# A change to a kernel

A Trainium2 kernel in raw Bass for eight cores. Each change is traced through the code before it is run; then its result is given, and at the end why.

## The inputs

From the reference program:

~~~python
D_MODEL = 1024
BATCH = 8
SEQ = 4096
DEPTH = 1
CHUNK = 64
SUB = 16
N_SUB = CHUNK // SUB
HG_DK = 128
HG_HEADS = D_MODEL // HG_DK
HG_DV = D_MODEL // HG_HEADS
HG_WIDTH = HG_HEADS * HG_DK
HG_VWIDTH = HG_HEADS * HG_DV
CONV_WIDTH = D_MODEL
CONV_TAPS = 31
FFN_HIDDEN = -(-8 * D_MODEL // (3 * 256)) * 256
DEEPNORM_ALPHA = (2 * DEPTH) ** 0.25
DEEPNORM_BETA = (8 * DEPTH) ** -0.25
LN_EPS = 1e-5
IN_WIDTH = 2 * HG_WIDTH + 2 * HG_VWIDTH + 2 * CONV_WIDTH + 2 * D_MODEL
IN_SPLITS = [HG_WIDTH,
             2 * HG_WIDTH,
             2 * HG_WIDTH + HG_VWIDTH,
             2 * HG_WIDTH + 2 * HG_VWIDTH,
             2 * HG_WIDTH + 2 * HG_VWIDTH + CONV_WIDTH,
             2 * HG_WIDTH + 2 * HG_VWIDTH + 2 * CONV_WIDTH,
             2 * HG_WIDTH + 2 * HG_VWIDTH + 2 * CONV_WIDTH + D_MODEL]
kernel_name = "hgrn2_conformer_conv_gated_hybrid"
def setup_inputs(seed: int = 0) -> dict:
    key = jax.random.key(seed)
    ks = jax.random.split(key, 20)
    f32 = jnp.float32
    def nrm(k, shape, scale):
        return jax.random.normal(k, shape, f32) * scale
    return {
        "x": jax.random.normal(ks[0], (BATCH, SEQ, D_MODEL), f32),
        "w_in": nrm(ks[1], (DEPTH, D_MODEL, IN_WIDTH), D_MODEL ** -0.5),
        "lb_param": nrm(ks[2], (DEPTH + 1, HG_WIDTH), 0.1),
        "hg_norm_g": 1.0 + nrm(ks[3], (DEPTH, HG_DV), 0.01),
        "w_hg_out": nrm(ks[4], (DEPTH, HG_VWIDTH, D_MODEL), HG_VWIDTH ** -0.5),
        "conv_w": nrm(ks[5], (DEPTH, CONV_TAPS, CONV_WIDTH), CONV_TAPS ** -0.5),
        "conv_b": nrm(ks[6], (DEPTH, CONV_WIDTH), 0.01),
        "conv_ln_g": 1.0 + nrm(ks[7], (DEPTH, CONV_WIDTH), 0.01),
        "conv_ln_b": nrm(ks[8], (DEPTH, CONV_WIDTH), 0.01),
        "w_conv_out": nrm(ks[9], (DEPTH, CONV_WIDTH, D_MODEL), CONV_WIDTH ** -0.5),
        "w_out": nrm(ks[10], (DEPTH, D_MODEL, D_MODEL), D_MODEL ** -0.5 * DEEPNORM_BETA),
        "ln1_g": 1.0 + nrm(ks[11], (DEPTH, D_MODEL), 0.01),
        "ln1_b": nrm(ks[12], (DEPTH, D_MODEL), 0.01),
        "w_ffn_in": nrm(ks[13], (DEPTH, D_MODEL, 2 * FFN_HIDDEN), D_MODEL ** -0.5),
        "w_ffn_out": nrm(ks[14], (DEPTH, FFN_HIDDEN, D_MODEL), FFN_HIDDEN ** -0.5 * DEEPNORM_BETA),
        "ln2_g": 1.0 + nrm(ks[15], (DEPTH, D_MODEL), 0.01),
        "ln2_b": nrm(ks[16], (DEPTH, D_MODEL), 0.01),
    }
~~~

## The kernel

This version passes the check below. Parts that the changes do not touch are left out, as marked.

~~~python
import numpy as np
from contextlib import ExitStack
import concourse.bass as bass
import concourse.mybir as mybir
from concourse.bass_utils import run_bass_kernel_spmd
F32 = mybir.dt.float32
BF16 = mybir.dt.bfloat16
AF = mybir.ActivationFunctionType
ALU = mybir.AluOpType
D = 1024
NH = 8
FFN = 2816
NJJ = FFN // 128
TAPS = 31
IN_W = 8192
ALPHA = 2.0 ** 0.25
LN_EPS = 1e-5
RMS_EPS = LN_EPS * 128.0
N_CORES = 8
SEQ = 4096
TS = 512
NST = SEQ // TS
GRAN = 256
ACT_SETS = {AF.Tanh: "A", AF.Silu: "A", AF.Ln: "B", AF.Exp: "B", AF.Sigmoid: "C"}
XLAT = 0.40
ACT_PEN = 2.6
ACT_HOLD = 0.0
DMA_RATE = 220000.0
class Prog:
    ENGS = ("pe", "act", "dve", "pool", "sp")
    SAME_SYNC = ("act", "dve", "pool")
    def __init__(self):
        self.ops = []
        self.lastw = {}
        self.readers = {}
        self.dsem_count = {}
        self.dsem_last = {}
        self.epoch = 0
    def add(self, eng, fn, reads=(), writes=(), dsem=None, dur=0.3, lat=0.0, tbl=None, nbytes=0, after=()):
        i = len(self.ops)
        deps = set(after)
        for r in reads:
            w = self.lastw.get(r)
            if w is not None:
                deps.add(w)
        for w_ in writes:
            lw = self.lastw.get(w_)
            if lw is not None:
                deps.add(lw)
            deps.update(self.readers.get(w_, ()))
        for r in reads:
            self.readers.setdefault(r, []).append(i)
        for w_ in writes:
            self.lastw[w_] = i
            self.readers[w_] = []
        deps.discard(i)
        op = dict(eng=eng, fn=fn, deps=deps, dsem=dsem, sig=False, dval=None, ep=self.epoch,
                  dur=dur, lat=lat, tbl=tbl, nbytes=nbytes)
        if dsem is not None:
            if dsem in self.dsem_last:
                deps.add(self.dsem_last[dsem])
            self.dsem_last[dsem] = i
            self.dsem_count[dsem] = self.dsem_count.get(dsem, 0) + 16
            op["dval"] = self.dsem_count[dsem]
        self.ops.append(op)
        return i
    def list_schedule(self):
        ops = self.ops
        n = len(ops)
        body = [i for i in range(n) if ops[i]["fn"] is not None]
        tailops = [i for i in range(n) if ops[i]["fn"] is None]
        succ = [[] for _ in range(n)]
        indeg = [0] * n
        for i in body:
            for d in ops[i]["deps"]:
                succ[d].append(i)
                indeg[i] += 1
        blev = [0.0] * n
        for i in reversed(body):
            m = 0.0
            for j in succ[i]:
                if blev[j] > m:
                    m = blev[j]
            op = ops[i]
            blev[i] = m + op["dur"] + op["lat"] + op["nbytes"] / DMA_RATE
        ready_t = [0.0] * n
        finish = [0.0] * n
        eng_free = {e: 0.0 for e in self.ENGS}
        dma_free = 0.0
        cur_tbl = None
        ready = {e: [] for e in self.ENGS}
        for i in body:
            if indeg[i] == 0:
                ready[ops[i]["eng"]].append(i)
        order = []
        left = len(body)
        while left:
            best = None
            for e in self.ENGS:
                lst = ready[e]
                if not lst:
                    continue
                if e == "act":
                    t_e = max(eng_free[e], min([ready_t[i] + (
                        ACT_HOLD if ops[i]["tbl"] not in (None, cur_tbl) else 0.0) for i in lst]))
                else:
                    t_e = max(eng_free[e], min([ready_t[i] for i in lst]))
                if best is None or t_e < best[0]:
                    best = (t_e, e)
            t_e, e = best
            lst = ready[e]
            cands = [i for i in lst if ready_t[i] <= t_e + 1e-9]
            if e == "act":
                now = [i for i in cands if ops[i]["tbl"] in (None, cur_tbl)]
                cands = now or cands
                i = max(cands, key=lambda q: (blev[q] - (ACT_PEN if (ops[q]["tbl"] not in (None, cur_tbl)) else 0.0), -q))
            else:
                i = max(cands, key=lambda q: (blev[q], -q))
            lst.remove(i)
            op = ops[i]
            dur = op["dur"]
            if e == "act" and op["tbl"] is not None and op["tbl"] != cur_tbl:
                dur += 1.3
                cur_tbl = op["tbl"]
            eng_free[e] = t_e + dur
            if op["dsem"] is not None:
                dma_free = max(dma_free, t_e + dur) + op["nbytes"] / DMA_RATE
                finish[i] = dma_free + op["lat"]
            else:
                finish[i] = t_e + dur + op["lat"]
            order.append(i)
            left -= 1
            for j in succ[i]:
                indeg[j] -= 1
                lat = 0.0 if ops[j]["eng"] == e and op["dsem"] is None else XLAT
                if finish[i] + lat > ready_t[j]:
                    ready_t[j] = finish[i] + lat
                if indeg[j] == 0:
                    ready[ops[j]["eng"]].append(j)
        order += tailops
        remap = {old: new for new, old in enumerate(order)}
        newops = [ops[i] for i in order]
        for op in newops:
            op["deps"] = {remap[d] for d in op["deps"]}
        self.ops = newops
        self.est_makespan = max(finish) if finish else 0.0
    def finalize(self):
        ops = self.ops
        for op in ops:
            keep = set()
            latest = {}
            for d in op["deps"]:
                dop = ops[d]
                if dop["dsem"] is not None:
                    keep.add(d)
                elif dop["eng"] != op["eng"] or op["eng"] in self.SAME_SYNC:
                    if d > latest.get(dop["eng"], -1):
                        latest[dop["eng"]] = d
            for d in latest.values():
                ops[d]["sig"] = True
                keep.add(d)
            op["deps"] = keep
        cnt = {}
        for op in ops:
            if op["dsem"] is None and op["sig"]:
                k = (op["eng"], op["ep"])
                cnt[k] = cnt.get(k, 0) + 1
                op["sval"] = cnt[k]
        self.max_sval = max(cnt.values()) if cnt else 0
        waited = {e: {} for e in self.ENGS}
        for op in ops:
            need = {}
            for d in op["deps"]:
                dop = ops[d]
                if dop["dsem"] is not None:
# ... lines 176 to 182 left out
            for key, val in need.items():
                if val > w.get(key, 0):
                    w[key] = val
                    waits.append((key, val))
            op["waits"] = waits
    def emit(self, block, esems, dsems):
        handles = {"pe": block.tensor, "act": block.scalar, "dve": block.vector,
                   "pool": block.gpsimd, "sp": block.sync}
        for ename in self.ENGS:
# ... lines 192 to 194 left out
            def body(eng, myops=myops, ename=ename):
                for op in myops:
                    for (kind, k), val in op["waits"]:
                        eng.wait_ge(dsems[k] if kind == "d" else esems[k], val)
                    if op["fn"] is None:
                        continue
                    inst = op["fn"](eng)
                    if op["dsem"] is not None:
                        inst.then_inc(dsems[op["dsem"]], 16)
                    elif op["sig"]:
                        inst.then_inc(esems[(ename, op["ep"])], 1)
            handles[ename](body)
class V:
    def __init__(self, ap, k):
        self.ap = ap
        self.k = k
    def r(self, pat, **kw):
        return V(self.ap.rearrange(pat, **kw), self.k)
    def bc(self, axis, shape):
        return V(self.ap.unsqueeze(axis).broadcast_to(shape), self.k)
class Tl:
    def __init__(self, nc, name, base, off, shape, dt):
        assert off % GRAN == 0
        self.esz = 4 if dt == F32 else 2
        n = 1
        for s in shape:
            n *= s
        self.bytes = n * self.esz
        self.off = off
        self.h = nc.alloc_sbuf_tensor_at("sb_" + name, [128] + list(shape), dt, offset=base + off)
        self.idx = np.arange(n).reshape(shape)
        self.cache = {}
    def __getitem__(self, sl):
        if not isinstance(sl, tuple):
            sl = (sl,)
        tag = str(sl)
        if tag not in self.cache:
            e = (self.off + self.idx[sl].ravel() * self.esz) // GRAN
            self.cache[tag] = [("m", int(g)) for g in np.unique(e)]
        return V(self.h[(slice(None),) + sl], self.cache[tag])
    def all(self):
        return self[tuple(slice(None) for _ in self.idx.shape)]
def fsz(ap):
    n = 1
    for d in ap.shape[1:]:
        n *= d
    return n
NPP = 64
NCST = 128 + 4 + TS
def build_nc():
    nc = bass.Bass("TRN2", target_bir_lowering=False)
    def din(name, shape):
        return nc.dram_tensor(name, shape, F32, kind="ExternalInput").ap()
    x_d = din("x", [SEQ, D])
    xt_d = din("xt", [NST, 128, 8 * TS])
    w1_d = din("w1", [NH, 6, 128, 1024])
    tp_d = din("tp", [8, 4, 128, 2048])
    wm_d = din("wm", [8, 128, 4 * 1024])
    wo_d = din("w_out", [D, D])
    f1_d = din("wf1", [NJJ, 128, 2048])
    f2_d = din("w_ffn_out", [FFN, D])
    pp_d = din("pp", [128, NPP])
    lnp_d = din("lnp", [128, 4, D])
    cst_d = din("cst", [128, NCST])
    out_d = nc.dram_tensor("out", [SEQ, D], F32, kind="ExternalOutput").ap()
    yD = nc.dram_tensor("yD", [8, 128, SEQ], F32, kind="Internal").ap()
    onD = nc.dram_tensor("onD", [128, NH, SEQ], BF16, kind="Internal").ap()
    mxD = nc.dram_tensor("mxD", [NST, 128, 8, TS], BF16, kind="Internal").ap()
    f1D = nc.dram_tensor("f1D", [NJJ, 128, 2048], BF16, kind="Internal").ap()
    P = Prog()
    es = ExitStack()
    with es:
        base = (nc.sbuf_base + 255) // 256 * 256
        room = nc.sbuf_usable_end - base
        K = 1024
        def tile(name, off, shape, dt):
            t = Tl(nc, name, base, int(off), shape, dt)
            assert t.off + t.bytes <= room, (name, t.off + t.bytes, room)
            return t
        class Bump:
            def __init__(self, at, end):
                self.at, self.end = int(at), int(end)
            def __call__(self, name, shape, dt):
                t = tile(name, self.at, shape, dt)
                self.at += (t.bytes + GRAN - 1) // GRAN * GRAN
                assert self.at <= self.end, (name, self.at, self.end)
                return t
        top = room // GRAN * GRAN
        c = Bump(0, 7 * K)
        identB = c("identB", [128], BF16)
        ones128 = c("ones128", [128], BF16)
        ones1024 = c("ones1024", [128], BF16)
        cst = c("cst", [NCST], F32)
        pp = c("pp", [NPP], F32)
        lbt = c("lbt", [4, NH], F32)
        st6 = [c(f"st{i}", [12], F32) for i in range(2)]
        mvs = [c(f"mv{i}", [2], F32) for i in range(2)]
        lgs = [c(f"lg{i}", [1], F32) for i in range(2)]
        rss = [c(f"rs{i}", [1], F32) for i in range(2)]
        mask = cst[0:128]
        e_rms = cst[128:129]
        e_ln = cst[129:130]
        e_ln4 = cst[130:131]
        scanmask = cst[132:132 + TS]
        xT = tile("xT", 7 * K, [NST, 8, TS], BF16)
        b = Bump(71 * K, top)
        NW = 10
        Wr = [b(f"W{i}", [8, 128], BF16) for i in range(NW)]
        Tp = [b(f"Tp{i}", [8, 2, 128], BF16) for i in range(4)]
        U2 = b("U2", [129, 32], BF16)
        Y2 = b("Y2", [32, 128], F32)
        YT = [b(f"YT{i}", [1024], F32) for i in range(4)]
        conv_end = b.at
        F = [[b(f"F{i}_{p}", [TS], F32) for i in range(4)] for p in range(2)]
# ... lines 309 to 324 left out
        NY = 11
# ... lines 326 to 332 left out
        un = [b2(f"un{i}", [8, TS], BF16) for i in range(2)]
        on = b2("on", [8, TS], BF16)
        wj = [tile(f"wj{i}", 71 * K + i * 8 * K, [4, 8, 128], BF16) for i in range(2)]
        b2 = Bump(conv_end, top)
        wj += [b2(f"wj{i}", [4, 8, 128], BF16) for i in range(2, 8)]
        mix = [b2(f"mix{i}", [TS], BF16) for i in range(4)]
        sab = [[b2(f"sab{i}_{q}", [TS], F32) for q in range(2)] for i in range(2)]
        wout = tile("wout", 7 * K, [8, D], BF16)
        wf2 = tile("wf2", 23 * K, [NJJ, D], BF16)
        lnt = tile("lnt", 71 * K, [4, D], F32)
        R = [tile(f"R{i}", Tp[0].off + i * 4 * K, [D], F32) for i in range(4)]
        mxi = [tile(f"mxi{i}", Tp[0].off + 16 * K + i * 8 * K, [8, TS], BF16) for i in range(2)]
        NF = 6
        f1r = [tile(f"f1r{i}", Tp[0].off + 32 * K + i * 4 * K, [2, 8, 128], BF16) for i in range(NF)]
        b3 = Bump(conv_end, top)
        actb = b3("actb", [NJJ, TS], BF16)
        hT = [b3(f"hT{i}", [8, TS], BF16) for i in range(2)]
        R += [b3(f"R{i}", [D], F32) for i in range(4, 8)]
        hb = [b3(f"hb{i}", [D], BF16) for i in range(2)]
        sg3 = [tile(f"sg{i}", 67 * K + i * 2 * K, [TS], F32) for i in range(2)]
        sg3 += [tile(f"sg{i}", 83 * K + i * 2 * K, [TS], F32) for i in range(2, 4)]
        psb = [es.enter_context(nc.psum_tensor(f"psb{i}", [128, 512], F32)) for i in range(8)]
        NEP = 8
        esems = {(e, ep): es.enter_context(nc.semaphore(f"s_{e}_{ep}"))
                 for e in ("pe", "act", "dve", "pool") for ep in range(NEP)}
        block = es.enter_context(nc.Block())
        def ks(*vs):
            out = []
            for v in vs:
                out += v.k
            return out
        def mm(out, lhsT, rhs, start, stop):
            o, l, r = out.ap, lhsT.ap, rhs.ap
            return P.add("pe", lambda e: e.matmul(o, lhsT=l, rhs=r, start=start, stop=stop), ks(lhsT, rhs), out.k,
                         dur=max(60, fsz(r)) / 2400.0 + 0.003, lat=0.15)
        def tr(out, in_):
            o, i, d = out.ap, in_.ap, identB.all().ap
            P.add("pe", lambda e: e.transpose(o, i, d), ks(in_, identB.all()), out.k, dur=0.06, lat=0.15)
        def act(out, in_, func, scale=None, bias=None):
            kw = {}
            rd = list(in_.k)
            ptr = 0
            for nm, v in (("scale", scale), ("bias", bias)):
                if v is None:
                    continue
                if isinstance(v, V):
                    kw[nm] = v.ap
                    rd += v.k
                    ptr += 1
                else:
                    kw[nm] = v
            o, i = out.ap, in_.ap
            return P.add("act", lambda e: e.activation(out=o, in_=i, func=func, **kw), rd, out.k,
                         dur=0.19 + fsz(o) / 1200.0 + 0.09 * ptr, tbl=ACT_SETS.get(func))
        def edur(eng, n, rate):
            return 0.16 + n / 960.0 / rate if eng == "dve" else 0.2 + n * 2.2 / 1200.0
        def tt(out, a, b_, op, eng="dve", rate=1.0):
            o, x, y = out.ap, a.ap, b_.ap
            return P.add(eng, lambda e: e.tensor_tensor(out=o, in0=x, in1=y, op=op), ks(a, b_), out.k,
                         dur=edur(eng, fsz(o), rate))
        def ts(out, a, s1, s2, op0, op1, eng="dve", rate=1.4):
            rd = list(a.k)
            sc = []
            for s in (s1, s2):
                if isinstance(s, V):
                    rd += s.k
                    sc.append(s.ap)
                else:
                    sc.append(s)
            o, x = out.ap, a.ap
            return P.add(eng, lambda e: e.tensor_scalar(out=o, in0=x, scalar1=sc[0], scalar2=sc[1], op0=op0, op1=op1),
                         rd, out.k, dur=(edur(eng, fsz(o), rate) if eng == "dve" else 0.2 + fsz(o) * 1.2 / 1200.0))
        def stt(out, a, s, b_, op0, op1, after=()):
            rd = ks(a, b_)
            if isinstance(s, V):
                rd += s.k
                sv = s.ap
            else:
                sv = s
            o, x, y = out.ap, a.ap, b_.ap
            return P.add("dve", lambda e: e.scalar_tensor_tensor(out=o, in0=x, scalar=sv, in1=y, op0=op0, op1=op1),
                         rd, out.k, dur=0.19 + fsz(o) / 960.0, after=after)
        def cp(out, in_, eng="dve", rate=1.0):
            if eng == "act":
                return act(out, in_, AF.Copy)
            o, i = out.ap, in_.ap
            return P.add(eng, lambda e: e.tensor_copy(out=o, in_=i), in_.k, out.k,
                         dur=(edur(eng, fsz(o), rate) if eng == "dve" else 0.2 + fsz(o) * 1.2 / 1200.0))
        def memset(out, val, eng="dve"):
            o = out.ap
            return P.add(eng, lambda e: e.memset(o, val), [], out.k, dur=0.1 + fsz(o) / 960.0)
        def vtr(out, in_):
            o, i = out.ap, in_.ap
            return P.add("dve", lambda e: e.transpose(out=o, in_=i), in_.k, out.k, dur=0.16 + fsz(o) / 960.0)
        dnames = []
        def dma(eng, out, in_, reads, writes, dsem, nbytes, after=()):
            if dsem not in dnames:
                dnames.append(dsem)
            return P.add(eng, lambda e: e.dma_start(out=out, in_=in_), reads, writes, dsem=dsem,
                         dur=(0.9 if eng == "pool" else 0.08), lat=2.0, nbytes=nbytes, after=after)
        def load(t, src, dsem, nbytes, cast=False, reads=(), after=()):
            return dma("pool" if cast else "sp", t.ap, src, list(reads), t.k, dsem, nbytes, after)
        ps_free = list(range(8))
        def newps():
            assert ps_free, "out of PSUM banks"
            i = ps_free.pop(0)
            return i
        def relps(*ids):
            for i in ids:
                assert i not in ps_free
                ps_free.append(i)
        def pv(i, a=0, z=512):
            return V(psb[i][:, a:z], [("ps", i)])
        def pv3(i, n):
            return V(psb[i][:].rearrange("p (a b) -> p a b", a=n), [("ps", i)])
        ctr = {}
        def ring(lst, name):
            i = ctr.get(name, 0)
            ctr[name] = i + 1
            return lst[i % len(lst)], i % len(lst)
        load(cst.all(), cst_d, "c0", 128 * NCST * 4)
        load(pp.all(), pp_d, "c1", 128 * NPP * 4)
        def wload(h, q):
            t, i = ring(Wr, "W")
            load(t.all(), w1_d[h, q].rearrange("p (k n) -> p k n", k=8), f"w{i}", 128 * 4096, cast=True)
            return t
        Wh = {}
        def xload(t, pieces):
            n = 8 // pieces
            for i in range(pieces):
                src = xt_d[t].rearrange("p (k n) -> p k n", k=8)[:, i * n:(i + 1) * n, :]
                load(xT[t, i * n:(i + 1) * n, :], src, f"x{t}_{i}", 128 * n * TS * 4, cast=True)
        Wh[("h", 0)] = [wload(0, 0)]
        xload(0, 4)
        Wh[("h", 0)] += [wload(0, q) for q in (1, 2, 3)]
        Wh[("g", 0)] = [wload(0, q) for q in (4, 5)]
        for t in range(1, NST):
            xload(t, 1)
        one = sgl[0]
        memset(one[0:128], 1.0 / 128.0)
        cp(ones128.all(), one[0:128])
        memset(one[128:256], 1.0 / 1024.0)
        cp(ones1024.all(), one[128:256])
        idf = sgl[1]
        memset(idf.all(), 0.0)
        memset(U2[0, :], 0.0)
        memset(Tb[0][0, :], 0.0)
        from_cst = V(cst.h[:, 0:128], cst[0:128].k)
        up = one[256:384]
        cp(up, from_cst)
        tt(idf[1:128], V(cst.h[:, 1:128], mask.k), V(cst.h[:, 0:127], mask.k), ALU.subtract)
        cp(idf[0:1], V(cst.h[:, 0:1], mask.k))
        cp(identB.all(), idf[0:128])
        lb0, lb1 = pp[0:8], pp[8:16]
        gn = pp[16:17]
        tt(lbt[3, :], lb0, lb1, ALU.subtract)
        act(lbt[0, :], lbt[3, :], AF.Sigmoid)
        ts(lbt[1, :], lbt[0, :], -0.5, 0.5, ALU.mult, ALU.add)
        ts(lbt[2, :], lbt[0, :], 0.5, -0.5, ALU.mult, ALU.add)
        ts(lbt[3, :], lbt[0, :], 0.5, 0.5, ALU.mult, ALU.add)
        def cbv(j):
            return pp[24 + j:25 + j]
        def cgv(j):
            return pp[32 + j:33 + j]
        def cbbv(j):
            return pp[40 + j:41 + j]
        last_pe = [0]
        def front(s):
            h, t = divmod(s, 8)
            p = s % 2
            if t == 0 and ("h", h) not in Wh:
                Wh[("h", h)] = [wload(h, q) for q in range(4)]
            wq, wf, wo, wi = Wh[("h", h)]
            F0, F1, F2, F3 = F[p]
            for (w, dst, fn) in ((wf, F1, AF.Tanh), (wq, F0, AF.Silu), (wo, og[p], AF.Silu)):
# ... lines 508 to 629 left out
        def conv(j):
# ... lines 631 to 641 left out
            for q4 in range(4):
# ... lines 643 to 646 left out
                yield
        def merged(gens):
            gens = list(gens)
            while gens:
                for g in list(gens):
                    try:
                        next(g)
                    except StopIteration:
                        gens.remove(g)
                        continue
                    yield
        def run(gens):
            for _ in merged(gens):
                pass
        def chain(*gens):
            for g in gens:
                yield from g
        def cast_f1(i, after):
            dma("pool", f1D[i], f1_d[i], [], [("f1D", i)], f"cf{i % 4}", 128 * 12288, after=[after])
        def lnconv(t):
# ... lines 667 to 694 left out
        def wmload(j):
            load(wj[j].all(), wm_d[j].rearrange("p (s k n) -> p s k n", s=4, k=8), f"wm{j}", 128 * 16384, cast=True)
        def onload(t):
            load(on.all(), onD[:, :, t * TS:(t + 1) * TS], "onl", 128 * 8192, reads=[("onD", t, h) for h in range(8)])
        def merge_tile(t):
# ... lines 700 to 719 left out
        P.epoch = 0
# ... lines 721 to 724 left out
        for s in range(64):
# ... lines 726 to 731 left out
            while gk < want:
                gg.append(glu(gk))
                gk += 1
                if gk % 8 == 0:
                    gg.append(conv(gk // 8 - 1))
            if gg:
                gens.append(chain(*gg))
            if s == 57:
                gens.append(lnconv(0))
            if s >= 8 and s % 2 == 0 and ncast < NJJ:
                cast_f1(ncast, last_pe[0])
                ncast += 1
            run(gens)
            if s == 62:
                wmload(0)
                wmload(1)
        while ncast < NJJ:
            cast_f1(ncast, last_pe[0])
            ncast += 1
        onload(0)
        for j in range(2, 8):
            wmload(j)
        for t in range(NST):
            P.epoch = 4 if t < 4 else 5
            gens = [merge_tile(t)]
            if t + 1 < NST:
                gens.append(lnconv(t + 1))
            if t == 2:
                load(wout.all(), wo_d.rearrange("(k p) n -> p k n", p=128), "wo", 128 * 32768, cast=True)
            if t >= 3:
                a, z = 4 * t - 12, 4 * t - 8
                load(wf2[a:z, :], f2_d[a * 128:z * 128, :].rearrange("(k p) n -> p k n", p=128), f"f2_{t}",
                     128 * 4096 * (z - a), cast=True)
            run(gens)
            if t + 1 < NST:
                onload(t + 1)
        load(lnt.all(), lnp_d, "lnt", 128 * 16384)
        load(wf2[20:22, :], f2_d[20 * 128:22 * 128, :].rearrange("(k p) n -> p k n", p=128), "f2_8", 128 * 8192, cast=True)
        f1q = []
        def f1load(t, jj):
            tl, i = ring(f1r, "f1r")
            load(tl.all(), f1D[jj].rearrange("p (s k n) -> p s k n", s=2, k=8), f"f1_{i}", 128 * 4096, reads=[("f1D", jj)])
            return tl
        def rload(t):
            for tb in range(4):
                i = (t % 2) * 4 + tb
                load(R[i].all(), x_d[t * TS + tb * 128:t * TS + tb * 128 + 128, :], f"r{i}", 128 * 4096)
        def mxload(t):
            load(mxi[t % 2].all(), mxD[t], f"mi{t % 2}", 128 * 8192, reads=[("mxD", t, j) for j in range(8)])
        def lnorm(r, gi, eps, hbt=None):
            q = ctr.get("ln", 0)
            ctr["ln"] = q + 1
            q %= 2
            s6, mv, lg, rs = st6[q], mvs[q], lgs[q], rss[q]
            for hf in range(2):
                o, i = s6[hf * 6:hf * 6 + 6], r[hf * 512:hf * 512 + 512]
                P.add("dve", lambda e, o=o.ap, i=i.ap: e.bn_stats(out=o, in_=i), i.k, o.k, dur=0.68)
            P.add("dve", lambda e, o=mv.all().ap, i=s6.all().ap: e.bn_aggr(out=o, in_=i), s6.all().k, mv.all().k, dur=0.2)
            act(lg.all(), mv[1:2], AF.Ln, bias=eps)
            act(rs.all(), lg.all(), AF.Exp, scale=-0.5)
            yield
            ts(r.all(), r.all(), mv[0:1], rs.all(), ALU.subtract, ALU.mult)
            tt(r.all(), r.all(), lnt[gi, :], ALU.mult)
            tt(r.all(), r.all(), lnt[gi + 1, :], ALU.add)
            if hbt is not None:
                cp(hbt.all(), r.all(), eng="act")
            yield
        def pre(t):
            rload(t)
            mxload(t)
            yield
            for tb in range(4):
                r = R[(t % 2) * 4 + tb]
                for hf in range(2):
                    ps = newps()
                    for kc in range(8):
                        mm(pv(ps), mxi[t % 2][kc, tb * 128:tb * 128 + 128], wout[kc, hf * 512:hf * 512 + 512],
                           kc == 0, kc == 7)
                    rv = r[hf * 512:hf * 512 + 512]
                    stt(rv, rv, 2.0 * ALPHA, pv(ps), ALU.mult, ALU.add)
                    relps(ps)
                    yield
                h_, _ = ring(hb, "hb")
                yield from lnorm(r, 0, e_ln4, h_)
                ps = newps()
                psv = V(psb[ps][:].bitcast(BF16), [("ps", ps)])
                for kc in range(8):
                    tr(V(psv.ap[:, kc * 128:kc * 128 + 128], psv.k), h_[kc * 128:kc * 128 + 128])
                cp(hT[t % 2][:, tb * 128:tb * 128 + 128], V(psv.ap.rearrange("p (a b) -> p a b", a=8), psv.k),
                   eng=("act" if tb % 2 else "dve"))
                relps(ps)
                yield
        def ffn1(t):
            for jj in range(NJJ):
                w = f1load(t, jj)
                pg, pu = newps(), newps()
                for (ps, si) in ((pg, 0), (pu, 1)):
                    for kc in range(8):
                        mm(pv(ps), w[si, kc, :], hT[t % 2][kc, :], kc == 0, kc == 7)
                sg, _ = ring(sg3, "sg3")
                act(sg.all(), pv(pg), AF.Silu)
                tt(actb[jj, :], sg.all(), pv(pu), ALU.mult)
                relps(pg, pu)
                yield
        def ffn2(t):
            for tb in range(4):
                i = (t % 2) * 4 + tb
                r = R[i]
                for hf in range(2):
                    ps = newps()
                    for kc in range(NJJ):
                        mm(pv(ps), actb[kc, tb * 128:tb * 128 + 128], wf2[kc, hf * 512:hf * 512 + 512],
                           kc == 0, kc == NJJ - 1)
                        if kc % 8 == 7:
                            yield
                    rv = r[hf * 512:hf * 512 + 512]
                    stt(rv, rv, ALPHA, pv(ps), ALU.mult, ALU.add)
                    relps(ps)
                    yield
                yield from lnorm(r, 2, e_ln)
                row = t * TS + tb * 128
                dma("sp", out_d[row:row + 128, :], r.all().ap, r.all().k, [], f"o{i}", 128 * 4096)
        P.epoch = 6
        run([pre(0)])
        for t in range(NST):
            P.epoch = 6 if t < 4 else 7
            gens = [chain(ffn1(t), ffn2(t))]
            if t + 1 < NST:
                gens.append(pre(t + 1))
            run(gens)
        dsems = {d: es.enter_context(nc.semaphore("d_" + d)) for d in dnames}
        P.add("sp", None)
        fin = P.ops[-1]
        P.list_schedule()
        P.finalize()
        print("list schedule: estimated makespan %.0f us, %d ops, max count %d, %d dma semaphores" % (
            P.est_makespan, len(P.ops), P.max_sval, len(dnames)))
        fin["waits"] = [(("d", f"o{i}"), P.dsem_count[f"o{i}"]) for i in range(8)]
        P.emit(block, esems, dsems)
    return nc
def make_consts():
    cst = np.zeros((128, NCST), np.float32)
    p = np.arange(128)[:, None]
    t = np.arange(128)[None, :]
    cst[:, 0:128] = (p <= t).astype(np.float32)
    cst[:, 128] = RMS_EPS
    cst[:, 129] = LN_EPS
    cst[:, 130] = 4.0 * LN_EPS
    m = np.zeros(TS, np.float32)
    m[::64] = 1.0
    cst[:, 132:132 + TS] = m
    return cst
def pack_params(lb_param, hg_norm_g, conv_b, conv_ln_g, conv_ln_b):
    pp = np.zeros((128, NPP), np.float32)
    pp[:, 0:16] = lb_param.reshape(2, NH, 128).transpose(2, 0, 1).reshape(128, 16)
    pp[:, 16] = hg_norm_g.reshape(128)
    pp[:, 24:32] = conv_b.reshape(8, 128).T
    pp[:, 32:40] = conv_ln_g.reshape(8, 128).T
    pp[:, 40:48] = conv_ln_b.reshape(8, 128).T
    return pp
def toeplitz(conv_w):
    m = np.zeros((1024, 2, 32, 32), np.float32)
    for r in range(32):
        for q in range(32):
# ... lines 896 to 899 left out
    m = m.reshape(8, 4, 32, 2, 32, 32)
    out = np.zeros((8, 4, 32, 32, 2, 4, 32), np.float32)
    for g in range(4):
        out[:, g, :, :, :, g, :] = m[:, g].transpose(0, 3, 1, 2, 4)
    out = out.reshape(8, 128, 4, 8 * 2 * 128).transpose(0, 2, 1, 3)
    return np.ascontiguousarray(out)
def blocks(w):
    n = w.shape[1] // 128
    return np.ascontiguousarray(w.reshape(8, 128, n, 128).transpose(2, 1, 0, 3)).reshape(n, 128, 1024)
def make_in_maps(x, w_in, lb_param, hg_norm_g, w_hg_out, conv_w, conv_b, conv_ln_g, conv_ln_b,
                 w_conv_out, w_out, ln1_g, ln1_b, w_ffn_in, w_ffn_out, ln2_g, ln2_b):
    f = lambda a: np.ascontiguousarray(np.asarray(a, dtype=np.float32))
    lnp = np.ascontiguousarray(np.broadcast_to(
        np.stack([f(ln1_g)[0], f(ln1_b)[0], f(ln2_g)[0], f(ln2_b)[0]])[None], (128, 4, D)))
    wb = blocks(f(w_in)[0]).reshape(8, 8, 128, 1024)
    w1 = np.ascontiguousarray(np.stack([wb[0], wb[1], wb[3], wb[2], wb[4], wb[5]], axis=1))
    w1 = w1[:, [0, 1, 2, 3, 4, 5]]
    wm = np.stack([wb[6], wb[7], blocks(f(w_conv_out)[0]), blocks(f(w_hg_out)[0])], axis=2)
# ... lines 918 to 930 left out
        maps.append(dict(shared, x=xs[i], xt=np.ascontiguousarray(xt).reshape(NST, 128, 8 * TS)))
    return maps
def kernel(**inputs):
    in_maps = make_in_maps(**inputs)
    nc = build_nc()
    res = run_bass_kernel_spmd(nc, in_maps, core_ids=list(range(N_CORES)))
    return np.stack([np.asarray(r["out"], dtype=np.float32) for r in res.results], axis=0)
~~~

## The check

Each version is built for the chip and then run in the instruction-level simulator with its race detector on. The run must end, and the outputs must be finite and agree with the reference within bounds. A version can fail by a data race, a semaphore race, a deadlock, NaN or inf, wrong values, a read of memory that it has not written, or a refusal by the build. The simulator fills memory that was never written with NaN and refuses most reads of bytes that still belong to an earlier tile.

## Change 1, to the kernel above

~~~diff
--- before.py
+++ after.py
@@ -36,7 +36,7 @@
         self.dsem_count = {}
         self.dsem_last = {}
         self.epoch = 0
-    def add(self, eng, fn, reads=(), writes=(), dsem=None, dur=0.3, lat=0.0, tbl=None, nbytes=0, after=()):
+    def add(self, eng, fn, reads=(), writes=(), dsem=None, dur=0.3, lat=0.0, tbl=None, nbytes=0, after=(), behind=()):
         i = len(self.ops)
         deps = set(after)
         for r in reads:
@@ -54,7 +54,7 @@
             self.lastw[w_] = i
             self.readers[w_] = []
         deps.discard(i)
-        op = dict(eng=eng, fn=fn, deps=deps, dsem=dsem, sig=False, dval=None, ep=self.epoch,
+        op = dict(eng=eng, fn=fn, behind=set(behind), deps=deps, dsem=dsem, sig=False, dval=None, ep=self.epoch,
                   dur=dur, lat=lat, tbl=tbl, nbytes=nbytes)
         if dsem is not None:
             if dsem in self.dsem_last:
@@ -72,7 +72,7 @@
         succ = [[] for _ in range(n)]
         indeg = [0] * n
         for i in body:
-            for d in ops[i]["deps"]:
+            for d in ops[i]["deps"] | ops[i]["behind"]:
                 succ[d].append(i)
                 indeg[i] += 1
         blev = [0.0] * n
@@ -132,9 +132,11 @@
             left -= 1
             for j in succ[i]:
                 indeg[j] -= 1
-                lat = 0.0 if ops[j]["eng"] == e and op["dsem"] is None else XLAT
-                if finish[i] + lat > ready_t[j]:
-                    ready_t[j] = finish[i] + lat
+                if i not in ops[j]["deps"]:
+                    ready_t[j] = max(ready_t[j], eng_free[e])
+                else:
+                    lat = 0.0 if ops[j]["eng"] == e and op["dsem"] is None else XLAT
+                    ready_t[j] = max(ready_t[j], finish[i] + lat)
                 if indeg[j] == 0:
                     ready[ops[j]["eng"]].append(j)
         order += tailops
@@ -240,7 +242,7 @@
         n *= d
     return n
 NPP = 64
-NCST = 128 + 4 + TS
+NCST = 128 + 4
 def build_nc():
     nc = bass.Bass("TRN2", target_bir_lowering=False)
     def din(name, shape):
@@ -287,6 +289,7 @@
         cst = c("cst", [NCST], F32)
         pp = c("pp", [NPP], F32)
         lbt = c("lbt", [4, NH], F32)
+        scm = c("scm", [TS], F32)
         st6 = [c(f"st{i}", [12], F32) for i in range(2)]
         mvs = [c(f"mv{i}", [2], F32) for i in range(2)]
         lgs = [c(f"lg{i}", [1], F32) for i in range(2)]
@@ -295,7 +298,6 @@
         e_rms = cst[128:129]
         e_ln = cst[129:130]
         e_ln4 = cst[130:131]
-        scanmask = cst[132:132 + TS]
         xT = tile("xT", 7 * K, [NST, 8, TS], BF16)
         b = Bump(71 * K, top)
         NW = 10
@@ -339,18 +341,19 @@
         sab = [[b2(f"sab{i}_{q}", [TS], F32) for q in range(2)] for i in range(2)]
         wout = tile("wout", 7 * K, [8, D], BF16)
         wf2 = tile("wf2", 23 * K, [NJJ, D], BF16)
-        lnt = tile("lnt", 71 * K, [4, D], F32)
+        lnt = [tile("lnt0", 71 * K, [2, D], F32)]
         R = [tile(f"R{i}", Tp[0].off + i * 4 * K, [D], F32) for i in range(4)]
         mxi = [tile(f"mxi{i}", Tp[0].off + 16 * K + i * 8 * K, [8, TS], BF16) for i in range(2)]
         NF = 6
         f1r = [tile(f"f1r{i}", Tp[0].off + 32 * K + i * 4 * K, [2, 8, 128], BF16) for i in range(NF)]
         b3 = Bump(conv_end, top)
         actb = b3("actb", [NJJ, TS], BF16)
-        hT = [b3(f"hT{i}", [8, TS], BF16) for i in range(2)]
+        hT = [tile("hT0", 79 * K, [8, TS], BF16), b3("hT1", [8, TS], BF16)]
+        lnt.append(b3("lnt1", [2, D], F32))
         R += [b3(f"R{i}", [D], F32) for i in range(4, 8)]
-        hb = [b3(f"hb{i}", [D], BF16) for i in range(2)]
+        hb = [tile(f"hb{i}", 87 * K + i * 2 * K, [D], BF16) for i in range(2)]
         sg3 = [tile(f"sg{i}", 67 * K + i * 2 * K, [TS], F32) for i in range(2)]
-        sg3 += [tile(f"sg{i}", 83 * K + i * 2 * K, [TS], F32) for i in range(2, 4)]
+        sg3 += [b3(f"sg{i}", [TS], F32) for i in range(2, 4)]
         psb = [es.enter_context(nc.psum_tensor(f"psb{i}", [128, 512], F32)) for i in range(8)]
         NEP = 8
         esems = {(e, ep): es.enter_context(nc.semaphore(f"s_{e}_{ep}"))
@@ -361,10 +364,10 @@
             for v in vs:
                 out += v.k
             return out
-        def mm(out, lhsT, rhs, start, stop):
+        def mm(out, lhsT, rhs, start, stop, behind=()):
             o, l, r = out.ap, lhsT.ap, rhs.ap
             return P.add("pe", lambda e: e.matmul(o, lhsT=l, rhs=r, start=start, stop=stop), ks(lhsT, rhs), out.k,
-                         dur=max(60, fsz(r)) / 2400.0 + 0.003, lat=0.15)
+                         dur=max(60, fsz(r)) / 2400.0 + 0.003, lat=0.15, behind=behind)
         def tr(out, in_):
             o, i, d = out.ap, in_.ap, identB.all().ap
             P.add("pe", lambda e: e.transpose(o, i, d), ks(in_, identB.all()), out.k, dur=0.06, lat=0.15)
@@ -425,11 +428,17 @@
             o, i = out.ap, in_.ap
             return P.add("dve", lambda e: e.transpose(out=o, in_=i), in_.k, out.k, dur=0.16 + fsz(o) / 960.0)
         dnames = []
+        row = {"on": True}
         def dma(eng, out, in_, reads, writes, dsem, nbytes, after=()):
             if dsem not in dnames:
                 dnames.append(dsem)
+            i = dma_add(eng, out, in_, reads, writes, dsem, nbytes, after, [row[eng]] if eng in row else [])
+            if row["on"]:
+                row[eng] = i
+            return i
+        def dma_add(eng, out, in_, reads, writes, dsem, nbytes, after, behind):
             return P.add(eng, lambda e: e.dma_start(out=out, in_=in_), reads, writes, dsem=dsem,
-                         dur=(0.9 if eng == "pool" else 0.08), lat=2.0, nbytes=nbytes, after=after)
+                         dur=(0.9 if eng == "pool" else 0.08), lat=2.0, nbytes=nbytes, after=after, behind=behind)
         def load(t, src, dsem, nbytes, cast=False, reads=(), after=()):
             return dma("pool" if cast else "sp", t.ap, src, list(reads), t.k, dsem, nbytes, after)
         ps_free = list(range(8))
@@ -450,8 +459,6 @@
             i = ctr.get(name, 0)
             ctr[name] = i + 1
             return lst[i % len(lst)], i % len(lst)
-        load(cst.all(), cst_d, "c0", 128 * NCST * 4)
-        load(pp.all(), pp_d, "c1", 128 * NPP * 4)
         def wload(h, q):
             t, i = ring(Wr, "W")
             load(t.all(), w1_d[h, q].rearrange("p (k n) -> p k n", k=8), f"w{i}", 128 * 4096, cast=True)
@@ -462,12 +469,21 @@
             for i in range(pieces):
                 src = xt_d[t].rearrange("p (k n) -> p k n", k=8)[:, i * n:(i + 1) * n, :]
                 load(xT[t, i * n:(i + 1) * n, :], src, f"x{t}_{i}", 128 * n * TS * 4, cast=True)
-        Wh[("h", 0)] = [wload(0, 0)]
+        wf0, _ = ring(Wr, "W")
+        load(YT[0].all(), w1_d[0, 1], "yt0", 128 * 4096)
+        load(pp.all(), pp_d, "c1", 128 * NPP * 4)
+        load(cst.all(), cst_d, "c0", 128 * NCST * 4)
         xload(0, 4)
-        Wh[("h", 0)] += [wload(0, q) for q in (1, 2, 3)]
-        Wh[("g", 0)] = [wload(0, q) for q in (4, 5)]
+        wq0, wo0, wi0 = [wload(0, q) for q in (0, 2, 3)]
+        Wh[("h", 0)] = [wq0, wf0, wo0, wi0]
+        Wh[("g", 0)] = [wload(0, q) for q in (5, 4)][::-1]
         for t in range(1, NST):
             xload(t, 1)
+        row["on"] = False
+        cp(wf0.all().r("p k n -> p (k n)"), YT[0].all(), rate=1.6)
+        memset(scm.all(), 0.0)
+        memset(V(scm.h[:, 0:TS:64], scm.all().k), 1.0)
+        scanmask = scm.all()
         one = sgl[0]
         memset(one[0:128], 1.0 / 128.0)
         cp(ones128.all(), one[0:128])
@@ -762,11 +778,10 @@
                 a, z = 4 * t - 12, 4 * t - 8
                 load(wf2[a:z, :], f2_d[a * 128:z * 128, :].rearrange("(k p) n -> p k n", p=128), f"f2_{t}",
                      128 * 4096 * (z - a), cast=True)
+            if t == NST - 1:
+                break
             run(gens)
-            if t + 1 < NST:
-                onload(t + 1)
-        load(lnt.all(), lnp_d, "lnt", 128 * 16384)
-        load(wf2[20:22, :], f2_d[20 * 128:22 * 128, :].rearrange("(k p) n -> p k n", p=128), "f2_8", 128 * 8192, cast=True)
+            onload(t + 1)
         f1q = []
         def f1load(t, jj):
             tl, i = ring(f1r, "f1r")
@@ -791,11 +806,13 @@
             act(rs.all(), lg.all(), AF.Exp, scale=-0.5)
             yield
             ts(r.all(), r.all(), mv[0:1], rs.all(), ALU.subtract, ALU.mult)
-            tt(r.all(), r.all(), lnt[gi, :], ALU.mult)
-            tt(r.all(), r.all(), lnt[gi + 1, :], ALU.add)
+            tt(r.all(), r.all(), lnt[gi][0, :], ALU.mult)
+            tt(r.all(), r.all(), lnt[gi][1, :], ALU.add)
             if hbt is not None:
                 cp(hbt.all(), r.all(), eng="act")
             yield
+        last_pre = [0]
+        last_ffn = [0]
         def pre(t):
             rload(t)
             mxload(t)
@@ -805,8 +822,9 @@
                 for hf in range(2):
                     ps = newps()
                     for kc in range(8):
-                        mm(pv(ps), mxi[t % 2][kc, tb * 128:tb * 128 + 128], wout[kc, hf * 512:hf * 512 + 512],
-                           kc == 0, kc == 7)
+                        last_pre[0] = mm(pv(ps), mxi[t % 2][kc, tb * 128:tb * 128 + 128],
+                                         wout[kc, hf * 512:hf * 512 + 512], kc == 0, kc == 7,
+                                         [last_pre[0]] if kc == 0 and last_pre[0] and t == 0 else [])
                     rv = r[hf * 512:hf * 512 + 512]
                     stt(rv, rv, 2.0 * ALPHA, pv(ps), ALU.mult, ALU.add)
                     relps(ps)
@@ -840,19 +858,27 @@
                 for hf in range(2):
                     ps = newps()
                     for kc in range(NJJ):
-                        mm(pv(ps), actb[kc, tb * 128:tb * 128 + 128], wf2[kc, hf * 512:hf * 512 + 512],
-                           kc == 0, kc == NJJ - 1)
+                        last_ffn[0] = mm(pv(ps), actb[kc, tb * 128:tb * 128 + 128], wf2[kc, hf * 512:hf * 512 + 512],
+                                         kc == 0, kc == NJJ - 1,
+                                         [last_ffn[0]] if kc == 0 and last_ffn[0] and t == NST - 1 else [])
                         if kc % 8 == 7:
                             yield
                     rv = r[hf * 512:hf * 512 + 512]
                     stt(rv, rv, ALPHA, pv(ps), ALU.mult, ALU.add)
                     relps(ps)
                     yield
-                yield from lnorm(r, 2, e_ln)
+                yield from lnorm(r, 1, e_ln)
                 row = t * TS + tb * 128
                 dma("sp", out_d[row:row + 128, :], r.all().ap, r.all().k, [], f"o{i}", 128 * 4096)
+        def late(n, g):
+            for _ in range(n):
+                yield
+            load(lnt[0].all(), lnp_d[:, 0:2, :], "lnt0", 128 * 8192)
+            yield from g
+        run(gens + [late(13, pre(0))])
+        load(lnt[1].all(), lnp_d[:, 2:4, :], "lnt1", 128 * 8192)
+        load(wf2[20:22, :], f2_d[20 * 128:22 * 128, :].rearrange("(k p) n -> p k n", p=128), "f2_8", 128 * 8192, cast=True)
         P.epoch = 6
-        run([pre(0)])
         for t in range(NST):
             P.epoch = 6 if t < 4 else 7
             gens = [chain(ffn1(t), ffn2(t))]
@@ -877,9 +903,6 @@
     cst[:, 128] = RMS_EPS
     cst[:, 129] = LN_EPS
     cst[:, 130] = 4.0 * LN_EPS
-    m = np.zeros(TS, np.float32)
-    m[::64] = 1.0
-    cst[:, 132:132 + TS] = m
     return cst
 def pack_params(lb_param, hg_norm_g, conv_b, conv_ln_g, conv_ln_b):
     pp = np.zeros((128, NPP), np.float32)
~~~

### Trace

1. The hunks in order.
 - `Prog.add` gains `behind`, stored on the op. `list_schedule` uses `deps | behind` for `succ` and `indeg`, and bumps `ready_t` differently for behind edges.
 - `NCST` drops to 132, and the mask moves to the new tile `scm` [TS] F32.
 - `lnt` splits into `lnt0` at 71K and `lnt1` in `b3`. `hT0` goes to 79K, `hb` to 87K, and `sg2/sg3` into `b3`.
 - `mm` and `dma` take behind edges, and a dict `row` chains the start-up DMAs per engine.
 - Start-up: `wf0` is filled through `YT[0]`, with a DVE cast. Other weight loads are reordered, and `scm` is filled by two memsets.
 - The phase 2 loop breaks at t = 7. `merge_tile(7)` then runs merged with `late(13, pre(0))`.
 - `lnorm` indices change from 0/2 to 0/1. `last_pre` and `last_ffn` order some PE groups.
 - `make_consts` drops the mask.

2. Scheduler: can a behind edge give a cycle or a lost wait? Each edge points to an index returned by an earlier `P.add`, so it goes backwards in code order. The union is a set, so an op in both counts once in `indeg`, and `succ` holds it once. The order stays topological over deps, and each engine stream is a subsequence of it, so no cross-engine cycle arises. `behind` is not remapped, but the printed parts of `finalize` read `op["deps"]`, which is. Real hazards still enter through `lastw` and `readers`. Behind edges carry no data, so needing no semaphore is right.

3. Name `row`: `dma` reads `row["on"]`, `row[eng]`. In `ffn2`, `row = t * TS + tb * 128` is an assignment inside that nested function, hence local, and does not rebind the dict. With engine keys "sp" and "pool", the first call finds no key and passes []. After `row["on"] = False`, later DMAs sit behind the last start-up DMA of their engine. Those start-up loads wait on nothing that later work produces.

4. Constant space: identB, ones128 and ones1024 take 768 B. `cst` is 528 B, padded to 768. `pp` and `lbt` take 512, `scm` 2048, and the eight small stat tiles 2048. The sum is 6144, under 7168. `e_ln4 = cst[130:131]` is inside 132, and the input array also has 132 columns.

5. Scan mask: is it equal? The old mask was zero with 1.0 at every 64th. The new one is `memset(scm.all(), 0.0)`, then 1.0 on `scm.h[:, 0:TS:64]`, columns 0, 64, ..., 448. Both name all eight granules, so the second depends on the first and DVE is in `SAME_SYNC`. The Trainium skill warns that the DVE drain does not protect a same-engine read-after-write; the semaphore here orders this pair of writes. `scanmask = scm.all()` is bound before `front` runs.

6. Start-up weights: does each matrix get its own block? `ring(Wr, "W")` gives slot 0 to `wf0`. The loads of q = 0, 2, 3 take slots 1, 2, 3, and `Wh[("h", 0)]` is `[wq0, wf0, wo0, wi0]`, matching `wq, wf, wo, wi`. `w1_d[0, 1]` is the q = 1 block. The q = 5, 4 loads take slots 4 and 5, and `[::-1]` returns q4, q5. The ring counter ends at 6 as before, so later slot groups are the same. The SP load is F32 into F32 `YT[0]`, [128, 1024], with no cast, as HWDGE requires. The cast is a DVE copy of 1024 elements, with a "yt0" wait. Later `conv` writes to `YT[0]` meet that read through granules.

7. Phase 3 map: `lnt0` 71–79K, `hT0` 79–87K, `hb` 87–91K, `R0` from 91K. The old `sg2` and `sg3` sat at 83K + 4K = 87K and 89K, so `hb` takes exactly their place. In `b3`, old: 22 + 16 + 16 + 4 = 58K. New: 22 + 8 + 8 + 16 + 4 = 58K. No live pair overlaps, and the end is unchanged.

8. Norm parameters: `lnt[0]` receives `lnp_d[:, 0:2, :]` and `lnorm(r, 0, ...)` uses its rows 0 and 1. `lnt[1]` receives rows 2:4 and is used by `lnorm(r, 1, e_ln)`. Both loads are added before their first reads in code order: `late` loads before `yield from g`, and `lnt1` before the `ffn2` loop.

9. The riskiest part: `pre(0)` is now traced among the steps of `merge_tile(7)`. Dependencies follow code order, so there is no untracked race, but an early overwrite of still-needed bytes would be a fault. `gens` after the break is `[merge_tile(7)]`. `merged` advances merge first, so late's loads are traced after merge's 14th advance, or after merge ends.
 - `lnt0` covers `wj0`, 71–79K. Later, `hT0` covers `wj1`, 79–87K. By then j = 0 and j = 1 need to be past. The yields of `merge_tile` are left out. Had it at most four per j, the 14th advance would be in j = 3 or beyond. `hT0` is written about five advances later.
 - `R0..3` occupy 91–107K and `mxi0` 107–115K. The placement of `un` and `on` is partly left out (the start of the first `b2`). `un` is allocated after lines that probably hold the 11 row buffers. If those are 2K each from 87K or 91K, `un[1]` starts at 117K or higher, beyond `mxi0`, and `on` lies beyond that. Row buffers serve `lnconv(7)`, finished in the t = 6 run. No printed line shows a clash.
 - `actb`, `f1r`, `lnt1` and `R4..7` are written only after that run in code order.

10. Data for `pre(0)`: `mxload(0)` reads `("mxD", 0, j)`, written by `merge_tile(0)`. `wout` is loaded at t = 2. The last `wf2` pieces are [16:20] at t = 7, placed before the break, and [20:22] after. `onload(t + 1)` runs for t = 0..6, as before.

11. PSUM: each `newps` in `pre` is followed by `relps` before its next yield, so it holds no bank across one. It needs one free bank at a time beside merge. `lnconv` formerly ran beside merge in the same way; its exact bank use is left out. Bank keys order accesses by whole bank, except two reads, between which `Prog.add` makes no dependency.

12. Epochs: `pre(0)` now counts in epoch 5, still among the allocated `NEP` of 8. Counts are assigned after scheduling, per (engine, epoch). The new DMA semaphores `lnt0` and `lnt1` each carry one load, so no shared counting occurs on them.

13. Weighing: no printed line breaks order, space or values. The riskiest access is the `lnt0` load over `wj0`, held back by `for _ in range(n): yield` with n = 13, and ordered by granule keys; the left-out merge body keeps some doubt. The forecast is a pass.

Verdict before the run: it passes the check (chance of passing: 84 in 100).

### Result

The version passed the check. It also gave the right result on a Trainium2 chip.

## Why change 1 passed

A near version read memory that it had not written, or went out of bounds:

~~~text
RuntimeError: Attempt to read data for sbuf tensor sb_wj0_142 (id: 105) accessed memory that's potentially conflicting with
  - sb_lnt_160 (line 224, 
~~~

From that version to this one (the hunks that bear on the fault; 7 others are left out):

~~~diff
--- before.py
+++ after.py
@@ -340,5 +342,5 @@
         wout = tile("wout", 7 * K, [8, D], BF16)
         wf2 = tile("wf2", 23 * K, [NJJ, D], BF16)
-        lnt = tile("lnt", 71 * K, [4, D], F32)
+        lnt = [tile("lnt0", 71 * K, [2, D], F32)]
         R = [tile(f"R{i}", Tp[0].off + i * 4 * K, [D], F32) for i in range(4)]
         mxi = [tile(f"mxi{i}", Tp[0].off + 16 * K + i * 8 * K, [8, TS], BF16) for i in range(2)]
@@ -347,5 +349,6 @@
         b3 = Bump(conv_end, top)
         actb = b3("actb", [NJJ, TS], BF16)
-        hT = [b3(f"hT{i}", [8, TS], BF16) for i in range(2)]
+        hT = [tile("hT0", 79 * K, [8, TS], BF16), b3("hT1", [8, TS], BF16)]
+        lnt.append(b3("lnt1", [2, D], F32))
         R += [b3(f"R{i}", [D], F32) for i in range(4, 8)]
         hb = [tile(f"hb{i}", 87 * K + i * 2 * K, [D], BF16) for i in range(2)]
@@ -785,6 +783,4 @@
             run(gens)
             onload(t + 1)
-        load(lnt.all(), lnp_d, "lnt", 128 * 16384)
-        load(wf2[20:22, :], f2_d[20 * 128:22 * 128, :].rearrange("(k p) n -> p k n", p=128), "f2_8", 128 * 8192, cast=True)
         f1q = []
         def f1load(t, jj):
@@ -878,6 +874,9 @@
             for _ in range(n):
                 yield
+            load(lnt[0].all(), lnp_d[:, 0:2, :], "lnt0", 128 * 8192)
             yield from g
         run(gens + [late(13, pre(0))])
+        load(lnt[1].all(), lnp_d[:, 2:4, :], "lnt1", 128 * 8192)
+        load(wf2[20:22, :], f2_d[20 * 128:22 * 128, :].rearrange("(k p) n -> p k n", p=128), "f2_8", 128 * 8192, cast=True)
         P.epoch = 6
         for t in range(NST):
~~~

The riskiest point is `lnt0`, which shares 71–79K with `wj[0]`, while `merge_tile(7)` now runs beside `pre(0)`. `Prog.add` derives dependencies from the order of `P.add` calls, so a load added before the reads of `wj[0]` replaces the old bytes first, and the granule keys then make those reads wait for the wrong writer. What keeps it right is `late(13, pre(0))`: its body yields 13 times and only then calls `load(lnt[0].all(), lnp_d[:, 0:2, :], "lnt0", 128 * 8192)`, in the 14th round of `merged`.

The near version broke this. After the `break`, it called `load(lnt.all(), lnp_d, "lnt", 128 * 16384)` before `run(gens + [late(13, pre(0))])`. A generator body runs only when advanced, so every read of `merge_tile(7)` was added after that load. Its 16 KiB at 71–87K covered `wj[0]` and `wj[1]`. The message names a read of `sb_wj0_142` in conflict with `sb_lnt_160`; the load waits for every read added before it, and no printed later code reads `wj`, so the reader is in `merge_tile(7)`, whose lines are left out.

Splitting `lnt` and moving its first half into `late` removes that write. The rule comes from the code; the message confirms the pair. `hT0`, over `wj[1]`, is first written about five rounds after the `lnt0` load.

The trace in hindsight. The deciding step is 9, which found the overlay of `lnt0` and `hT0` on `wj0` and `wj1` and the 14th advance. Recounted: constants sum to 6144 B of 7168, `b3` stays at 58K, and the `hT0` write follows five advances after the load. Step 9 assumed the yields per j in `merge_tile` and the places of `un` and `on`; step 6 leaned on the unseen `conv`, and step 11 left bank use in `lnconv` and `merge_tile` open. The pass in the simulator shows no clash on those points, and the correct chip result agrees with it.

To carry over. When a generator is merged with later work that reuses its buffers, and dependencies follow the order of the add calls, check that each overwriting load is added after the generator's last read of those bytes, since the tracker only orders what it is given.
